# A change to a kernel

A Trainium2 kernel in raw Bass. Each change is traced through the code before it is run; then its result is given, and at the end why.

## The inputs

From the reference program:

~~~python
D_MODEL = 2048
BATCH = 1
SEQ = 512
DEPTH = 1
GRID_W = 64
CTX_LEN = 256
NORM_EPS = 1e-6
N_ADA = 6
D_LRU = D_MODEL // 2
LRU_HEADS = D_LRU // 128
LRU_BW = D_LRU // LRU_HEADS
CONV_W = 4
CONV_LEFT = 2
RGLRU_C = 8.0
D_POOL = D_MODEL // 4
POOL_WINDOWS = (2, 4, 8, 16)
N_POOL_GROUPS = len(POOL_WINDOWS)
POOL_GC = D_POOL // N_POOL_GROUPS
POOL_OUT_GC = D_MODEL // N_POOL_GROUPS
D_FOURIER = D_MODEL // 4
FOURIER_GROUPS = 4
FOURIER_GC = D_FOURIER // FOURIER_GROUPS
N_BRANCHES = 3
I_YA = D_LRU
I_XB = 2 * D_LRU
I_XC = I_XB + D_POOL
I_G = I_XC + D_FOURIER
D_IN = I_G + N_BRANCHES * D_MODEL
D_FF = ((8 * D_MODEL + 3 * 256 - 1) // (3 * 256)) * 256
kernel_name = "hybrid_gated_lru_pool_fourier_dit"
_drawn_inputs = setup_inputs
def setup_inputs(seed: int = 0) -> dict:
    key = jax.random.key(seed)
    ks = jax.random.split(key, 26)
    f32 = jnp.float32
    def nrm(k, shape, scale):
        return jax.random.normal(k, shape, f32) * scale
    a_init = jax.random.uniform(ks[15], (DEPTH, 2, D_LRU), f32, 0.9, 0.999) ** (1.0 / RGLRU_C)
    return {
        'x': nrm(ks[0], (BATCH, SEQ, D_MODEL), 1.0),
        'c': nrm(ks[1], (BATCH, D_MODEL), 1.0),
        'ctx': nrm(ks[2], (BATCH, CTX_LEN, D_MODEL), 1.0),
        'c_ctx': nrm(ks[3], (D_MODEL,), 1.0),
        'w_ada': nrm(ks[4], (DEPTH, D_MODEL, N_ADA * D_MODEL), 0.5 * D_MODEL ** -0.5),
        'b_ada': nrm(ks[5], (DEPTH, N_ADA * D_MODEL), 0.1),
        'norm1_g': 1.0 + nrm(ks[6], (DEPTH, D_MODEL), 0.05),
        'norm2_g': 1.0 + nrm(ks[7], (DEPTH, D_MODEL), 0.05),
        'w_in': nrm(ks[8], (DEPTH, D_MODEL, D_IN), D_MODEL ** -0.5),
        'conv_w': nrm(ks[9], (DEPTH, CONV_W, D_LRU), CONV_W ** -0.5),
        'conv_b': nrm(ks[10], (DEPTH, D_LRU), 0.02),
        'lru_wa': nrm(ks[11], (DEPTH, 2, LRU_HEADS, LRU_BW, LRU_BW), LRU_BW ** -0.5),
        'lru_ba': nrm(ks[12], (DEPTH, 2, LRU_HEADS, LRU_BW), 0.02),
        'lru_wx': nrm(ks[13], (DEPTH, 2, LRU_HEADS, LRU_BW, LRU_BW), LRU_BW ** -0.5),
        'lru_bx': nrm(ks[14], (DEPTH, 2, LRU_HEADS, LRU_BW), 0.02),
        'lru_lambda': jnp.log(a_init) - jnp.log1p(-a_init),
        'w_lru_out': nrm(ks[16], (DEPTH, D_LRU, D_MODEL), D_LRU ** -0.5),
        'w_pool': nrm(ks[17], (DEPTH, N_POOL_GROUPS, POOL_GC, POOL_OUT_GC), POOL_GC ** -0.5),
        'pool_scale': 1.0 + nrm(ks[18], (DEPTH, D_MODEL), 0.05),
        'w_fourier': nrm(ks[19], (DEPTH, D_FOURIER, D_MODEL), D_FOURIER ** -0.5),
        'b_gate': nrm(ks[20], (DEPTH, N_BRANCHES * D_MODEL), 0.02),
        'w_out': nrm(ks[21], (DEPTH, D_MODEL, D_MODEL), D_MODEL ** -0.5),
        'w_ffn_in': nrm(ks[22], (DEPTH, D_MODEL, 2 * D_FF), D_MODEL ** -0.5),
        'w_ffn_out': nrm(ks[23], (DEPTH, D_FF, D_MODEL), D_FF ** -0.5),
        'norm_f_g': 1.0 + nrm(ks[24], (D_MODEL,), 0.05),
    }
def setup_inputs(seed=0):
    import zlib
    import numpy as np
    out = dict(_drawn_inputs(seed))
    spreads = {}
    factors = {'norm2_g': 3.702, 'lru_ba': 55.615, 'lru_bx': 29.275, 'pool_scale': 7.342, 'b_gate': 8.0}
    for name, (base, spread) in spreads.items():
        noise = np.random.default_rng([zlib.crc32(name.encode()), seed]).standard_normal(out[name].shape)
        drawn = base * np.exp(spread * noise) if base else spread * noise
        out[name] = jnp.asarray(drawn.astype(out[name].dtype))
    for name, factor in factors.items():
        out[name] = (out[name] * factor).astype(out[name].dtype)
    return out
~~~

## The kernel

This version passes the check below. Parts that the changes do not touch are left out, as marked.

~~~python
from contextlib import ExitStack
import numpy as np
import concourse.bass as bass
from concourse import mybir
F32 = mybir.dt.float32
F32R = mybir.dt.float32r
ALU = mybir.AluOpType
ACT = mybir.ActivationFunctionType
ds = bass.ds
P = 128
D = 2048
T = 512
TC = 256
KT = D // P
GRID_W = 64
ROWS = T // GRID_W
D_LRU = D // 2
HEADS = D_LRU // P
I_YA, I_XB, I_G = D_LRU, 2 * D_LRU, 2 * D_LRU + D // 2
D_FF = ((8 * D + 3 * 256 - 1) // (3 * 256)) * 256
EPS = 1e-6
RGLRU_C = 8.0
TCAT = TC + T
PADX = TC + 5
# ... lines 25 to 30 stand in the diff
NWIN = NPAIR - 4
HK = KT // 2
TH = T // 2
ORDER = ("A11", "S2", "S1", "A22", "A12", "S3", "S4")
NG = NPAIR // 4
LAST = 3 * NG - 1
G_XA = 0
# ... lines 38 to 47 left out
C_BADA, C_N1, C_N2 = 0, 96, 112
C_BG, C_PS, C_CW, C_CB, C_NF = 128, 176, 192, 224, 232
C_BA, C_BX, C_LAM, C_C, C_CC = 248, 264, 280, 296, 312
NPRM = 328
PRM_ROWS = (128, 120, 80)
class Chain:
    def __init__(self, eng, sem):
        self.eng, self.sem, self.n, self.shift = eng, sem, 0, 0
    def link(self, ins):
        self.n += 1
        ins.then_inc(self.sem, 1)
        self.eng.wait_ge(self.sem, self.n + self.shift)
# ... lines 60 to 65 left out
def build(nc, x, c, ctx_in, c_ctx, w_ada, b_ada, norm1_g, norm2_g, w_in, conv_w, conv_b, lru_wa, lru_ba,
          lru_wx, lru_bx, lru_lambda, w_lru_out, w_pool, pool_scale, w_fourier, b_gate, w_out,
          w_ffn_in, w_ffn_out, norm_f_g, consts, dft, out, x_fm):
    with ExitStack() as stack:
# ... lines 70 to 79 left out
        def sb(name, region, shape, dt=F32, off=0):
            return nc.alloc_sbuf_tensor_at(name, [P, *shape], dt, offset=where[region] + off)
# ... lines 82 to 87 left out
        w_lo = sb("w_lo", "raw", [RING, UC, UN], F32R)
        w_hi = sb("w_hi", "hi", [RING, UC, UN], F32R)
# ... lines 90 to 92 left out
        out_tm = sb("out_tm", "u_hi", [4, D])
# ... lines 94 to 96 left out
        prm_rows = sb("prm_rows", "mix", [3, P], F32, 16 * kb)
        xcv = sb("xcv", "mix", [TCAT])
        la = sb("la", "mix", [2, TCAT], F32, 3 * kb)
        lb = sb("lb", "mix", [2, TCAT], F32, 9 * kb)
        lt = sb("lt", "mix", [2, TCAT], F32, 15 * kb)
        ld = sb("ld", "mix", [TCAT], F32, 21 * kb)
        lcs = sb("lcs", "mix", [TC], F32, 24 * kb)
        lh = sb("lh", "mix", [2, T], F32, 25 * kb)
        pw_a = sb("pw_a", "mix", [ROWS, 80], F32, 29 * kb)
# ... lines 106 to 111 stand in the diff
        v_f = sb("v_f", "yx", [KT, T])
        t_f = sb("t_f", "lru", [4, HK, TH])
        t_lo = sb("t_lo", "lru", [4, HK, TH], F32R)
        t_hi = sb("t_hi", "yx", [4, HK, TH], F32R)
        hid0 = sb("hid0", "ada", [2, 2, T])
        wf, wl, wh = ({}, {}), ({}, {}), {}
        for name, r0, o0, r1, o1 in (("A11", "mix", 0, "raw", 0), ("A12", "mix", 4, "raw", 4), ("S3", "mix", 8, "raw", 8),
                                     ("A22", "mix", 12, "raw", 12), ("S1", "mix", 16, "hi", 0), ("S2", "mix", 20, "mix", 20),
                                     ("S4", "mix", 24, "hi", 4)):
# ... lines 121 to 123 left out
        for name, r, o in (("A11", "mix", 28), ("S2", "pf", 0), ("S1", "pf", 4), ("A22", "ada", 8), ("A12", "ada", 0),
                           ("S3", "ada", 4), ("S4", "hi", 8)):
            wh[name] = sb(f"h_{name}", r, [HK, P], F32R, o * kb)
        hidb = sb("hidb", "hi", [2, T], F32, 12 * kb)
# ... lines 128 to 150 left out
        x_tok = sb("x_tok", "u_hi", [4, D])
        ctx_tok = sb("ctx_tok", "hi", [2, D])
        squares = sb("squares", "pf", [D])
# ... lines 154 to 158 left out
        cv32 = sb("cv32", "ada", [KT, 32])
        rstd_x = sb("rstd_x", "ada", [TCAT], F32, 2 * kb)
        diag = sb("diag", "ada", [6, P], F32, 5 * kb)
        ada_row = sb("ada_row", "ada", [2, 256], F32, 8 * kb)
# ... lines 163 to 168 left out
        ident, cs128, inv_cnt = const[:, 0:128], const[:, 128:384], const[:, 384:640]
        ones = misc("ones", [P])
        prm = misc("prm", [NPRM])
        cvec = misc("cvec", [KT, 2])
        mod1 = misc("mod1", [2, 2, KT])
        gsc1 = misc("gsc1", [2, KT])
# ... lines 175 to 177 left out
        lam = misc("lam", [6, 16])
        ssum = misc("ssum", [6])
        rstd = misc("rstd", [6])
# ... lines 181 to 183 left out
        eps_t = misc("eps_t", [1])
        spare = misc("spare", [1])
        main = stack.enter_context(nc.psum_tensor("main", [P, 4, 512], F32))
        aux = stack.enter_context(nc.psum_tensor("aux", [P, 4, 512], F32))
        aux_flat = aux[:, :, :].rearrange("p b n -> p (b n)")
        def sem(name):
            return stack.enter_context(nc.semaphore(name))
        unit_landed = [sem(f"unit_landed{s}") for s in range(RING)]
        const_landed = sem("const_landed")
        prm_landed = [sem(f"prm_landed{r}") for r in range(3)]
        tok_landed = [sem(f"tok_landed{s}") for s in range(6)]
        ada_landed = [sem(f"ada_landed{s}") for s in range(ADA_RING)]
# ... lines 196 to 201 left out
        hi_done, lo_done, unit_used = sem("hi_done"), sem("lo_done"), sem("unit_used")
        pair_free = [sem("pair_free0"), sem("pair_free1")]
        ctx_free = [sem("ctx_free0"), sem("ctx_free1")]
        act_chain, dve_chain = sem("act_chain"), sem("dve_chain")
        prm_turned, prm_ready = sem("prm_turned"), sem("prm_ready")
        cv_zeroed, cvec_ready = sem("cv_zeroed"), sem("cvec_ready")
        root_done, diag_done, rstd_spread = sem("root_done"), sem("diag_done"), sem("rstd_spread")
        raw_turned, raw_out = sem("raw_turned"), sem("raw_out")
        ada_used, row_out, row_turned, mod_out = sem("ada_used"), sem("row_out"), sem("row_turned"), sem("mod_out")
        u_aff, u_hi_done, u_lo_done = sem("u_aff"), sem("u_hi_done"), sem("u_lo_done")
        nabs_ready, z_ready, c2_ready = sem("nabs_ready"), sem("z_ready"), sem("c2_ready")
# ... lines 213 to 249 left out
        def landed(eng, base, per, i, u):
            eng.wait_ge(unit_landed[u % RING], (base // RING + u // RING + 1) * 16 + i * (16 * per // RING))
# ... lines 252 to 260 left out
        ada_t = w_ada[0].rearrange("(c p) n -> p c n", p=P)
# ... lines 262 to 268 left out
        hid_fm = nc.dram_tensor("hidden_feature_major", (P, NPAIR, T), F32, kind="Internal").ap()
        block = stack.enter_context(nc.Block())
        @block.sync
        def _(sp):
            def unit(base, per, i, u, src, raw_only=False):
                if not (base == 0 and u < RING and isinstance(i, int) and i == 0):
                    sp.wait_ge(unit_used, base + u - RING + 1 + i * per)
# ... lines 276 to 287 stand in the diff
                else:
                    q, j = u % 4, u // 4
                unit(0, 8, 0, u, in_t[:, UC * q:UC * q + UC, j * UN:j * UN + UN])
            sp.dma_start(const[:, :], consts).then_inc(const_landed, 16)
            for i in range(4):
                sp.dma_start(x_tok[:, i, :], x[0, P * i:P * i + P, :]).then_inc(tok_landed[i], 16)
            for i in range(2):
# ... lines 295 to 306 stand in the diff
                xa_unit(u)
            def window(h, hh, p, base, per, i, u0):
                if not isinstance(h, int) or h >= 2:
                    sp.wait_ge(gates_done, h * 2 - 2)
                sp.dma_start(gate_w[:, p, 0, :, :], lru_wa[0][:, ds(h, 1), :, :].rearrange("d h i j -> (h i) d j")).then_inc(gw_landed[p], 16)
                sp.dma_start(gate_w[:, p, 1, :, :], lru_wx[0][:, ds(h, 1), :, :].rearrange("d h i j -> (h i) d j")).then_inc(gw_landed[p], 16)
# ... lines 313 to 319 left out
            def mix(i):
                def gcols(branch):
                    return ds(i * UN + (I_G + branch * D), UN)
                u = 0
                for what in ("pool", "four", "lru"):
# ... lines 325 to 334 left out
                    elif what == "four":
                        src = four_t[:, :, ds(i // 2, 1), ds((i % 2) * UN, UN)]
                        unit(G_MIX, 16, i, u, src.rearrange("p c g n -> p c (g n)"))
                        u += 1
                    else:
                        for k in range(2):
                            src = lru_t[:, UC * k:UC * k + UC, ds(i // 2, 1), ds((i % 2) * UN, UN)]
# ... lines 342 to 355 left out
            def up(base, per, i, b):
                for g in range(4):
                    col = (g % 2) * D_FF + (g // 2) * UN
                    for k in range(4):
                        src = ffi_t[:, UC * k:UC * k + UC, ds(b * (2 * UN) + col, UN)]
                        unit(base, per, i, 4 * g + k, src)
            def wino_load(p, c, b, v):
                k0 = 0 if v in ("A11", "S3") else HK
                col = (D_FF if v in ("S3", "A22") else 0) + 4 * P
                sp.dma_start(wf[b][v][:, :, :], ffi_t[:, k0:k0 + HK, ds(p * P + col, P)]).then_inc(raw_landed[b][v], 16)
# ... lines 366 to 377 left out
            for g in range(2, 4):
                for k in range(4):
                    col = (g % 2) * D_FF + UN
# ... lines 381 to 383 left out
            for n, v in enumerate(("A11", "A12", "S3", "A22")):
                sp.wait_ge(unit_used, G_FF0 + 13 + n)
# ... lines 386 to 456 left out
            for t in range(4):
# ... lines 458 to 460 left out
                sp.dma_start(out[0, P * t:P * t + P, 12 * P:D], out_tm[:, t, 12 * P:D]).then_inc(out_stored, 16)
            sp.wait_ge(out_stored, 128)
        @block.scalar
        def _(act):
            chain = Chain(act, act_chain)
            def hi(base, per, i, u):
                landed(act, base, per, i, u)
                act.activation(w_hi[:, u % RING], w_raw[:, u % RING], ACT.Copy).then_inc(hi_done, 1)
# ... lines 469 to 472 left out
                    (2, 48, c, 16), (2, 64, c_ctx, 16)]
            for r, first, src, n in rows:
                if len(src.shape) == 1:
                    src = src.rearrange("(a b) -> a b", b=P)
                elif len(src.shape) == 3:
                    src = src.rearrange("d h b -> (d h) b")
# ... lines 479 to 484 stand in the diff
                act.activation(cv32[:, :, v], prm[:, col:col + 16], ACT.Silu)
            for v, col in enumerate((C_C, C_CC)):
                ins = act.activation(cvec[:, :, v], prm[:, col:col + 16], ACT.Silu)
# ... lines 488 to 516 stand in the diff
            hi(0, 8, 0, 9)
            xa_out(0, 0)
            xa_out(0, 1)
            for u in range(8, 16):
                hi(0, 8, 0, u + 2)
                if u % 4 == 3:
                    xa_out(1, u // 4 - 2)
            def decay(h, d):
                hd = d * 8 + h
                act.wait_ge(gates_done, h * 2 + d + 1)
                act.activation(la[:, d, :], aux_flat[:, 256:1024], ACT.Tanh, bias=prm_h(C_BA, d, h), scale=0.5)
                act.activation(lb[:, d, :], aux_flat[:, 1280:2048], ACT.Tanh, bias=prm_h(C_BX, d, h), scale=0.5).then_inc(tanh_done, 1)
                act.wait_ge(tanh_done, h * 2 + d + 1)
                cc = c2[:, ds(hd, 1)]
                act.activation(lt[:, d, :], la[:, d, :], ACT.Tanh, bias=cc, scale=cc)
                act.activation(la[:, d, :], la[:, d, :], ACT.Exp, bias=cc, scale=cc).then_inc(decay_done, 1)
            def prm_h(col, d, h):
                return prm[:, ds(h + (col + 8 * d), 1)]
            def roots(h):
                for d in range(2):
                    act.wait_ge(q_done, h * 2 + d + 1)
                    act.activation(lt[:, d, :], lt[:, d, :], ACT.Sqrt, scale=-0.25).then_inc(root_q, 1)
# ... lines 539 to 541 left out
            def product_hi(h):
                act.wait_ge(prod_done, h + 1)
                act.activation(act_r[:, ds(h, 1), 0, :], act_f[:, ds(h, 1), 1, :], ACT.Copy).then_inc(act_hi, 1)
            def window(h, hh, p, base, per, i, u0, first=False):
# ... lines 546 to 559 left out
                act.wait_ge(unit_used, base + u0 + 4 + i * per)
                act.activation(yx[:, ds(h * 2, 2), :], main[:, 2 * p:2 * p + 2, :], ACT.Copy).then_inc(pair_free[p], 1)
# ... lines 562 to 568 left out
            def chunk_out(t):
# ... lines 570 to 573 left out
                act.activation(xcs[:, t % 2, :, :], main[:, 2 * p:2 * p + 2, :].rearrange("p b (g n) -> p (b g) n", n=256),
                               ACT.Copy).then_inc(pair_free[p], 1)
            def ada2(i, cc):
                q = cc % 2
                act.wait_ge(ada2_used[q], i * 8 + cc // 2)
                act.dma_start(ada2_pc[:, q, :], ada_t[:, cc, ds(i * 1024 + 2 * D, 1024)]).then_inc(ada2_landed[q], 16)
            def branch_gate(i, u, used):
                k = (3, 8, 13).index(u)
                branch = (1, 2, 0)[k]
                act.wait_ge(unit_used, used)
# ... lines 584 to 587 left out
                for n in range(2):
                    ins = act.activation(gate[:, n, :], main[:, n, :], ACT.Sigmoid,
                                         bias=prm[:, ds(i * 2 + (C_BG + 16 * branch + n), 1)])
                ins.then_inc(pair_free[0], 1)
            def mixed_hi(k):
                act.activation(u_hi[:, k, :], mixed[:, k, :], ACT.Copy).then_inc(m_hi, 1)
            def mix(i, u0=0, last=False):
# ... lines 595 to 605 left out
                if last:
                    act.wait_ge(gate_used, 14)
                    act.wait_ge(unit_used, G_OUT - 2)
# ... lines 609 to 629 left out
            for g in range(4):
                act.wait_ge(four_done, g + 1)
                act.activation(four_hi[:, g, :], four_f[:, g, :], ACT.Copy).then_inc(four_hi_done, 1)
# ... lines 633 to 637 left out
            def out_steps(i, first=False, last=False):
                for u in range(8):
# ... lines 640 to 644 left out
                    if u == 3 or (u == 7 and not last):
# ... lines 646 to 651 left out
                        act.activation(dst[:, :, :], mixed[:, rows, :], ACT.Square).then_inc(sq_done, 1)
# ... lines 653 to 660 left out
            act.activation(sq[:, 0, :], mixed[:, 14, :], ACT.Square).then_inc(sq_done, 1)
            act.wait_ge(pair_free[1], Q_OUT // 2 + 4)
            act.activation(sq[:, 1, :], mixed[:, 15, :], ACT.Square).then_inc(sq_done, 1)
            act.dma_start(x1_fm[:, 14:16, :], mixed[:, 14:16, :]).then_inc(x1_stored, 16)
            act.wait_ge(ms_ready, 1)
            act.activation(rmid[:, :], aux[:, 2, 0:4], ACT.Sqrt, bias=eps_t[:, :], scale=1.0 / D).then_inc(rms_ready, 1)
            for k in range(KT):
                act.wait_ge(v_aff, k + 1)
                act.activation(u_hi[:, k, :], v_f[:, k, :], ACT.Identity, bias=mod2[:, 16 + k:17 + k]).then_inc(v_hi, 1)
# ... lines 670 to 672 left out
            def silu_pair(pr, used):
                act.wait_ge(unit_used, G_FF0 + used)
                act.wait_ge(pair_free[1], Q_FF0 // 2 + pr)
                act.activation(gate[:, :, :], main[:, 0:2, :], ACT.Silu).then_inc(pair_free[0], 1)
            def split_t(j):
                act.wait_ge(t_sum, 4)
                act.wait_ge(v_lo, KT)
                act.activation(t_hi[:, j, :, :], t_f[:, j, :, :], ACT.Copy).then_inc(t_hi_done, 1)
            def half_bank(b, j):
                return (aux, main)[b][:, j, 0:TH]
            def split(p, c, b, v, first=False):
# ... lines 684 to 686 left out
                elif v == "S4":
                    act.wait_ge(unit_used, G_FF0 + 16)
                elif v in ("A12", "S3"):
                    act.wait_ge(hid0_stored[("A12", "S3").index(v)], 16)
                if v[0] == "A":
                    act.wait_ge(raw_landed[b][v], c * 16 + 16)
                else:
                    act.wait_ge(w_sum, p * 4 + ("S1", "S3", "S2", "S4").index(v) + 1)
                act.activation(wh[v][:, :, :], wf[b][v][:, :, :], ACT.Copy).then_inc(w_hi_done, 1)
# ... lines 696 to 701 left out
            def period(p, c, cn, b, first=False, last=False, extra=None):
# ... lines 703 to 710 left out
                act.activation(pa, half_bank(b, 0), ACT.Copy).then_inc(a_done, 1)
# ... lines 712 to 717 left out
                act.activation(pb, half_bank(b, 2), ACT.Copy).then_inc(b_done, 1)
# ... lines 719 to 744 left out
            def hidden_hi(c, b, prev):
# ... lines 746 to 748 left out
                act.activation(hb_h[b][:, :, :], hb_f[b][:, :, :], ACT.Copy).then_inc(b_hi, 1)
            def down_hi(c, b, u):
                n = 3 * b + u
                act.wait_ge(bw_landed[n], c * 16 + 16)
                act.activation(bw_h[n][:, :, :], bw_f[n][:, :, :], ACT.Copy).then_inc(b_hi, 1)
# ... lines 754 to 772 left out
            def squares_out(q0):
                for u in range(3):
# ... lines 775 to 778 left out
                    act.activation(dst[:, :, :], x1b[u][:, :, :], ACT.Square).then_inc(sq2_done, 1)
# ... lines 780 to 785 left out
            def fin_evac(q):
                act.wait_ge(fin_turned, q + 1)
                act.activation(out_tm[:, :, (2 * q + 1) * P:(2 * q + 2) * P],
                               main[:, 3, :].rearrange("p (t f) -> p t f", f=P), ACT.Copy).then_inc(fin_out_a, 1)
# ... lines 790 to 807 left out
            for h in range(2):
                cols = slice(h * TH, h * TH + TH)
                for j in range(4):
                    k = 12 + j
                    act.wait_ge(x2_ready, 4 * h + j + 1)
                    act.activation(sqt[:, j, cols], x1b[j // 2][:, j % 2, cols], ACT.Square).then_inc(sqt_done, 1)
                    act.activation(x_fin[j // 2][:, j % 2, cols], x1b[j // 2][:, j % 2, cols], ACT.Copy,
                                   scale=prm[:, C_NF + k:C_NF + k + 1]).then_inc(xt_ready, 1)
                act.wait_ge(ms2_ready, h + 1)
                ms = (main[:, 0, 0:2], main[:, 2, 0:2])[h]
                act.activation(rfin[:, 2 * h:2 * h + 2], ms, ACT.Sqrt, bias=eps_t[:, :], scale=1.0 / D).then_inc(rms2_ready, 1)
                act.wait_ge(rfin_ready, h + 1)
                act.wait_ge(tail_turned, h + 1)
                for t in range(2):
                    src = main[:, 2 + t, :] if h == 0 else main[:, t, :]
                    act.activation(out_tm[:, 2 * h + t, 12 * P:D], src, ACT.Copy,
                                   scale=rfin[:, 2 * h + t:2 * h + t + 1]).then_inc(new_scaled, 1)
        @block.tensor
        def _(pe):
# ... lines 827 to 832 left out
            def unit(base, per, i, u, p, moving, first, last, half=None):
                pe.wait_ge(lo_done, splits(base, per, i, u))
                for n in range(2):
                    for cc in range(UC):
                        h, l = moving(cc)
                        ins = triple(main[:, 2 * p + n, :], u % RING, cc, n, h, l,
                                     first and cc == 0, last and cc == UC - 1)
                    if half and n == 0:
                        ins.then_inc(half, 1)
# ... lines 842 to 855 stand in the diff
                for q in range(4):
                    if i:
                        pe.wait_ge(raw_out, 4 * i + q - 3)
                    for a in range(4):
# ... lines 860 to 898 stand in the diff
                dst = aux[:, 0, P * i:P * i + P] if i < 4 else aux[:, 1, P * (i - 4):P * (i - 3)]
# ... lines 900 to 917 stand in the diff
                for k in range(4):
                    u = 8 + 4 * j + k
                    pe.wait_ge(lo_done, u + 1)
                    for n in range(2):
                        for cc in range(UC):
                            ins = xa_step(u % RING, cc, UC * k + cc, j, n)
                    ins.then_inc(unit_used, 1)
            def gates(h, hh, p, d):
                pe.wait_ge(gw_landed[p], hh * 32 + 32)
# ... lines 927 to 932 stand in the diff
                    ins = pe.matmul(aux[:, 2 * ty + 1, :], w, xcv[:, TC:TCAT], start=True, stop=True)
                ins.then_inc(gates_done, 1)
            def window(h, hh, p, base, per, i, u0):
                pe.wait_ge(pair_free[p], hh + 2)
                for k in range(4):
# ... lines 938 to 945 stand in the diff
                window(i * 2 + 2, i + 1, 0, G_YX + 4, 8, i, 4)
            window(7, 3, 1, G_YX + 28, 4, 0, 0)
            def channels(t):
                p = (Q_FOUR + 1 + t) % 2
                pe.wait_ge(pair_free[p], (Q_FOUR + 1 + t) // 2)
                for g in range(4):
                    ins = pe.matmul(main[:, 2 * p + g // 2, (g % 2) * 256:(g % 2) * 256 + 256],
                                    yx[:, 12 + g, t * P:t * P + P], cs128, start=True, stop=True)
                ins.then_inc(chunk_ready, 1)
            def tokens(t):
# ... lines 956 to 958 left out
                for g in range(4):
                    pe.matmul(aux[:, g, 0:NCOS], xcs[:, t % 2, g, 0:P], dft_t[:, t, 0:NCOS], start=(t == 0), stop=False)
                    ins = pe.matmul(aux[:, g, NCOS:T], xcs[:, t % 2, g, P:2 * P], dft_t[:, t, NCOS:T], start=False, stop=(t == 3))
# ... lines 962 to 972 left out
            def mix(i, first=False):
                u = 0
                for j, what in enumerate(("g", "pool", "g", "four", "g", "lru")):
# ... lines 976 to 986 left out
                    elif what == "pool":
# ... lines 988 to 992 left out
                        ins.then_inc(unit_used, 1)
# ... lines 994 to 1031 left out
            pe.matmul(aux[:, 1, :], ones[:, :], diag2[:, :, :].rearrange("p t n -> p (t n)"), start=True, stop=True).then_inc(mid_spread, 1)
# ... lines 1033 to 1038 left out
            def up_first():
                for p in range(2):
                    pe.wait_ge(pair_free[p], Q_FF0 // 2)
                for k in range(3):
                    pe.wait_ge(lo_done, splits(G_FF0, 16, 0, 2 * k + 1))
                    for c in range(UC):
                        pe.wait_ge(v_lo, UC * k + c + 1)
                        for p in range(2):
# ... lines 1047 to 1049 left out
                            if c == UC - 1:
                                ins.then_inc(unit_used, 1)
# ... lines 1052 to 1155 left out
            def half_tile(h, j):
                u, n = j // 2, j % 2
                cols = slice(h * TH, h * TH + TH)
# ... lines 1159 to 1194 left out
            for j in range(4):
                ins = tail_turn(0, j, main[:, 2:4, :])
# ... lines 1197 to 1200 left out
            mean_old(main[:, 2, 0:2], 1)
            pe.wait_ge(rms2_ready, 1)
            for j in range(3):
                tail_turn(1, j, main[:, 0:2, :])
            mean_new(main[:, 2, 0:2], 1)
            tail_turn(1, 3, main[:, 0:2, :]).then_inc(tail_turned, 1)
        @block.vector
        def _(dve):
            chain = Chain(dve, dve_chain)
            link = chain.link
            def lo(base, per, i, u):
                s = u % RING
                dve.wait_ge(hi_done, splits(base, per, i, u))
                dve.tensor_tensor(w_lo[:, s], w_raw[:, s], w_hi[:, s].bitcast(F32), ALU.subtract).then_inc(lo_done, 1)
# ... lines 1215 to 1229 stand in the diff
                    dve.tensor_copy(dst, main[:, q, :].rearrange("p (a b) -> p a b", b=P)).then_inc(raw_out, 1)
# ... lines 1231 to 1236 stand in the diff
            link(dve.reciprocal(den, den))
            link(dve.tensor_tensor(s1, den, z, ALU.mult))
            link(dve.tensor_tensor(s2, s1, s1, ALU.mult))
            link(dve.tensor_scalar(poly, s2, 1.0 / 15, None, ALU.mult))
            for k in (13, 11, 9, 7, 5, 3):
                link(dve.scalar_tensor_tensor(poly, poly, 1.0 / k, s2, ALU.add, ALU.mult))
            link(dve.scalar_tensor_tensor(poly, poly, 1.0, s1, ALU.add, ALU.mult))
            link(dve.tensor_scalar(lam[:, 0, :], lam[:, 0, :], 0.0, None, ALU.max))
            link(dve.scalar_tensor_tensor(poly, poly, 2.0, lam[:, 0, :], ALU.mult, ALU.add))
            dve.tensor_scalar(c2[:, :], poly, 1e-20, -RGLRU_C / 2, ALU.max, ALU.mult).then_inc(c2_ready, 1)
            dve.wait_ge(rstd_spread, 1)
            dve.tensor_copy(rstd_x[:, 0:T], aux[:, 0, :])
            link(dve.tensor_copy(rstd_x[:, T:TCAT], aux[:, 1, 0:TC]))
            for u in range(2):
                lo(0, 8, 0, u)
            def u_scale(k):
                dve.scalar_tensor_tensor(u_f[:, k, :], x_raw[:, k, :], gsc1[:, 0, k:k + 1], rstd_x[:, 0:T],
                                         ALU.mult, ALU.mult).then_inc(u_aff, 1)
                dve.scalar_tensor_tensor(ctx_f[:, k, :], ctx_f[:, k, :], gsc1[:, 1, k:k + 1], rstd_x[:, T:TCAT],
                                         ALU.mult, ALU.mult).then_inc(u_aff, 1)
            def u_low(k):
                for v, (f, l, h) in enumerate(((u_f, u_lo, u_hi), (ctx_f, ctx_lo, ctx_hi))):
# ... lines 1259 to 1293 stand in the diff
            lo(0, 8, 0, 9)
            xa_out(0, 0)
            xa_out(0, 1)
            for u in range(8, 16):
                lo(0, 8, 0, u + 2)
                if u % 4 == 3:
                    xa_out(1, u // 4 - 2)
            def conv(h):
                row = ds(h, 1)
                def tap(k):
                    return prm[:, ds(h + (C_CW + 8 * k), 1)]
                if not isinstance(h, int) or h:
                    dve.wait_ge(gated, h * 2)
                for k in range(4):
                    for a, b, n in ((0, 0, TC), (TC, PADX - 2, T)):
                        src = pad[:, row, b + k:b + k + n].rearrange("p o n -> p (o n)")
# ... lines 1310 to 1317 left out
            def mid(h):
                for d in range(2):
# ... lines 1320 to 1322 left out
                    dve.scalar_tensor_tensor(lt[:, d, :], ld[:, :], 1.0, lt[:, d, :], ALU.add, ALU.mult).then_inc(q_done, 1)
            def gate_input(h):
                for d in range(2):
                    dve.wait_ge(tanh_done, h * 2 + d + 1)
                    dve.scalar_tensor_tensor(lb[:, d, :], lb[:, d, :], 1.0, xcv[:, :], ALU.add, ALU.mult).then_inc(gated, 1)
            def final(h):
# ... lines 1329 to 1340 left out
                dve.tensor_tensor(pad[:, ds(h, 1), 0:T].rearrange("p o n -> p (o n)"), lh[:, 0, :], lh[:, 1, :], ALU.add).then_inc(lru_done, 1)
            def product(h):
                dve.wait_ge(lru_done, h + 1)
                dve.wait_ge(gelu_done, h + 1)
                dve.tensor_tensor(act_f[:, ds(h, 1), 1, :], pad[:, ds(h, 1), 0:T], yx[:, ds(h, 1), :], ALU.mult).then_inc(prod_done, 1)
# ... lines 1346 to 1362 left out
            for j in range(2):
                dve.wait_ge(pair_free[j], 2)
                dve.wait_ge(ctx_free[j], 2)
# ... lines 1366 to 1373 left out
            def pool_group(g):
# ... lines 1375 to 1380 left out
                src, dst, n = pw_a, pw_b, 80
                for k in range(g + 1):
                    n -= 1 << k
                    link(dve.tensor_tensor(dst[:, :, 0:n], src[:, :, 0:n], src[:, :, (1 << k):(1 << k) + n], ALU.add))
                    src, dst = dst, src
# ... lines 1386 to 1410 left out
            def merge(i, u):
                k = (4, 9, 15).index(u)
                dst = mixed[:, ds(i * 2, 2), :]
                dve.wait_ge(unit_used, i * 16 + (G_MIX + u + 1))
# ... lines 1415 to 1421 left out
                else:
                    dve.tensor_tensor(gate[:, :, :], main[:, 2:4, :], gate[:, :, :], ALU.mult).then_inc(pair_free[1], 1)
# ... lines 1424 to 1426 left out
                    dve.tensor_tensor(dst, dst, gate[:, :, :], ALU.add).then_inc(gate_used, 1)
# ... lines 1428 to 1479 left out
            def out_steps(i, first=False, last=False):
                for u in range(8):
# ... lines 1482 to 1489 left out
                    if u % 4 == 1 and not first:
                        dve.wait_ge(sq_done, i * 2 + j)
                        dve.wait_ge(sq_added, i * 2 + (j - 2))
                        dve.tensor_tensor(sq_acc[:, :, :], sq_acc[:, :, :], sq[:, :, :], ALU.add).then_inc(sq_added, 1)
                    if u % 4 == 3:
# ... lines 1495 to 1498 left out
                        dve.wait_ge(unit_used, i * 8 + (G_OUT + u + 1))
# ... lines 1500 to 1512 left out
            def v_scale(k):
                dve.scalar_tensor_tensor(v_f[:, k, :], mixed[:, k, :], gsc2[:, k:k + 1], aux[:, 1, :],
                                         ALU.mult, ALU.mult).then_inc(v_aff, 1)
            v_scale(0)
            for k in range(KT):
# ... lines 1518 to 1520 left out
                dve.scalar_tensor_tensor(u_lo[:, k, :], v_f[:, k, :], mod2[:, 16 + k:17 + k],
                                         u_hi[:, k, :].bitcast(F32), ALU.add, ALU.subtract).then_inc(v_lo, 1)
# ... lines 1523 to 1525 left out
            def token_sum(j):
# ... lines 1527 to 1531 left out
                for k in range(HK):
                    shift = dsh[:, k:k + 1] if j == 2 else mod2[:, 16 + HK + k:17 + HK + k]
                    src = v_f[:, HK + k, 0:TH] if j == 3 else v_f[:, HK + k, TH:T]
# ... lines 1535 to 1540 left out
            def hidden_pair(pr):
                dve.wait_ge(unit_used, G_FF0 + 8 * pr + 8)
                dve.wait_ge(pair_free[0], Q_FF0 // 2 + pr + 1)
                dve.tensor_tensor(hid0[:, pr, :, :], gate[:, :, :], main[:, 2:4, :], ALU.mult).then_inc(pair_free[1], 1)
# ... lines 1545 to 1697 left out
            for h in range(2):
                cols = slice(h * TH, h * TH + TH)
# ... lines 1700 to 1747 left out
~~~

## The check

Each version is built for the chip and then run in the instruction-level simulator with its race detector on. The run must end, and the outputs must be finite and agree with the reference within bounds. A version can fail by a data race, a semaphore race, a deadlock, NaN or inf, wrong values, a read of memory that it has not written, or a refusal by the build. The simulator fills memory that was never written with NaN and refuses most reads of bytes that still belong to an earlier tile. The race detector takes semaphore waits and drains, with what follows from them, as order. Queue order serves between TensorE's matmuls and transposes, except in the row-tile case below; on another engine it does not order a compute instruction's write after an earlier compute instruction's read, whatever the distance. It also counts as data races, when nothing orders them, two engines on one PSUM bank and 32-partition quadrant, reads included; two matmuls from different row tiles of one tiling mode into one bank and quadrant; and two Pool instructions in which different Q7 cores both read or both write the same 16 partitions, the cores being counted from each operand's start partition. A wait on an engine's compute instruction covers its earlier compute instructions. Most reads of SBUF or PSUM bytes last written under another tensor's name are refused, padding included.

## Change 1, to the kernel above

~~~diff
--- before.py
+++ after.py
@@ -25,6 +25,9 @@
 NCOS = T // 2 + 1
 RING = 4
 ADA_RING = 4
+RANGES = ((0, 2), (2, 4), (6, 4), (10, 4), (14, 2))
+PIECES = [(r, m) for r, (k0, nk) in enumerate(RANGES) for m in range(2 * nk)]
+RANGE_END = [2 * (k0 + nk) for k0, nk in RANGES]
 UC = 4
 UN = 256
 NPAIR = D_FF // P
@@ -106,6 +109,7 @@
         pw_b = sb("pw_b", "mix", [ROWS, 80], F32, 25 * kb)
         mixed = sb("mixed", "mix", [KT, T])
         ada_pc = sb("ada_pc", "lru", [ADA_RING, 2, 2, 512])
+        ada_pq = sb("ada_pq", "lru", [ADA_RING, 4, 2, 256])
         pad = sb("pad", "lru", [HEADS, 1024])
         act_f = sb("act_f", "lru", [HEADS, 2, T])
         act_r = sb("act_r", "lru", [HEADS, 2, T], F32R)
@@ -276,12 +280,16 @@
                 dst = w_raw[:, u % RING, 0, :] if raw_only else w_raw[:, u % RING, :, :]
                 sp.dma_start(dst, src).then_inc(unit_landed[u % RING], 16)
             def ada_piece(n):
-                q, m = n // 8, n % 8
+                r, m = PIECES[n]
+                k0, nk = RANGES[r]
                 if n >= ADA_RING:
                     sp.wait_ge(ada_used, n - ADA_RING + 1)
                 for t in range(2):
-                    src = ada_t[:, 2 * m:2 * m + 2, t * D + q * 512:t * D + q * 512 + 512]
-                    sp.dma_start(ada_pc[:, n % ADA_RING, :, t, :], src).then_inc(ada_landed[n % ADA_RING], 16)
+                    if nk == 4:
+                        src, dst = ada_t[:, 2 * m:2 * m + 2, t * D + P * k0:t * D + P * k0 + 512], ada_pc[:, n % ADA_RING, :, t, :]
+                    else:
+                        src, dst = ada_t[:, 4 * m:4 * m + 4, t * D + P * k0:t * D + P * k0 + 256], ada_pq[:, n % ADA_RING, :, t, :]
+                    sp.dma_start(dst, src).then_inc(ada_landed[n % ADA_RING], 16)
             def xa_unit(u):
                 if u < 8:
                     q, j = u // 2, u % 2
@@ -295,12 +303,10 @@
                 sp.dma_start(ctx_tok[:, i, :], ctx_in[0, P * i:P * i + P, :]).then_inc(tok_landed[4 + i], 16)
             for n in range(32):
                 ada_piece(n)
-                if n == 3:
-                    for u in range(RING):
-                        xa_unit(u)
-                if n in (18, 26):
-                    xa_unit(n // 4)
-                    xa_unit(n // 4 + 1)
+                if n in (1, 6, 22, 30):
+                    first = 2 * (1, 6, 22, 30).index(n)
+                    xa_unit(first)
+                    xa_unit(first + 1)
             sp.wait_ge(raw_out, 16)
             sp.dma_start(x_fm, x_raw[:, :, :]).then_inc(x_stored, 16)
             for u in range(8, 16):
@@ -479,6 +485,13 @@
                 else:
                     src = src.rearrange("d (a b) -> (d a) b", b=P)
                 act.dma_start(prm_rows[first:first + n, r, :], src).then_inc(prm_landed[r], 16)
+            def root(i):
+                act.wait_ge(tok_landed[i], 16)
+                tok = x_tok[:, i, :] if i < 4 else ctx_tok[:, i - 4, :]
+                chain.link(act.activation(squares[:, :], tok, ACT.Square, accum_out=ssum[:, i:i + 1]))
+                act.activation(rstd[:, i:i + 1], ssum[:, i:i + 1], ACT.Sqrt, bias=eps_t[:, :], scale=1.0 / D).then_inc(root_done, 1)
+            for i in range(3):
+                root(i)
             act.wait_ge(prm_ready, 1)
             act.wait_ge(cv_zeroed, 1)
             for v, col in enumerate((C_C, C_CC)):
@@ -488,29 +501,27 @@
             ins.then_inc(cvec_ready, 1)
             act.wait_ge(nabs_ready, 1)
             act.activation(lam[:, 2, :], lam[:, 1, :], ACT.Exp).then_inc(z_ready, 1)
-            for i in range(6):
-                act.wait_ge(tok_landed[i], 16)
-                tok = x_tok[:, i, :] if i < 4 else ctx_tok[:, i - 4, :]
-                chain.link(act.activation(squares[:, :], tok, ACT.Square, accum_out=ssum[:, i:i + 1]))
-                act.activation(rstd[:, i:i + 1], ssum[:, i:i + 1], ACT.Sqrt, bias=eps_t[:, :], scale=1.0 / D).then_inc(root_done, 1)
+            for i in range(3, 6):
+                root(i)
             act.wait_ge(raw_turned, 24)
             for u in range(2):
                 hi(0, 8, 0, u)
-            for q in range(4):
-                act.wait_ge(ada_used, 8 * q + 8)
-                if q >= 2:
-                    act.wait_ge(row_turned, q - 1)
-                act.activation(ada_row[:, q % 2, :], aux[:, 2, 0:256], ACT.Copy).then_inc(row_out, 1)
-                for k in range(4 * q, 4 * q + 4):
+            for r, (k0, nk) in enumerate(RANGES):
+                act.wait_ge(ada_used, RANGE_END[r])
+                if r >= 2:
+                    act.wait_ge(row_turned, r - 1)
+                act.activation(ada_row[:, r % 2, 0:64 * nk], aux[:, 2, 0:64 * nk], ACT.Copy).then_inc(row_out, 1)
+                for k in range(k0, k0 + nk):
                     act.wait_ge(u_aff, 2 * k + 1)
                     act.activation(u_hi[:, k, :], u_f[:, k, :], ACT.Identity, bias=mod1[:, 0, 0, k:k + 1]).then_inc(u_hi_done, 1)
                     act.wait_ge(u_aff, 2 * k + 2)
                     act.activation(ctx_hi[:, k, :], ctx_f[:, k, :], ACT.Identity, bias=mod1[:, 1, 0, k:k + 1]).then_inc(u_hi_done, 1)
-                if q < 3:
-                    hi(0, 8, 0, 2 * q + 2)
-                    hi(0, 8, 0, 2 * q + 3)
+                if r in (0, 2, 3):
+                    u = 2 * (0, 2, 3).index(r) + 2
+                    hi(0, 8, 0, u)
+                    hi(0, 8, 0, u + 1)
             def xa_out(i, j):
-                act.wait_ge(unit_used, 8 if i == 0 else 8 + 4 * j + 4)
+                act.wait_ge(unit_used, 7 + j if i == 0 else 8 + 4 * j + 4)
                 act.activation(pad[:, 4 * i + 2 * j:4 * i + 2 * j + 2, PADX:PADX + T], main[:, 2 * j:2 * j + 2, :],
                                ACT.Copy).then_inc(pair_free[j], 1)
             hi(0, 8, 0, 8)
@@ -842,14 +853,13 @@
                 ins.then_inc(unit_used, 1)
             def u_of(k):
                 return lambda cc: (u_hi[:, UC * k + cc, :], u_lo[:, UC * k + cc, :])
-            pe.wait_ge(const_landed, 16)
-            col = 0
-            for r, n in enumerate(PRM_ROWS):
-                pe.wait_ge(prm_landed[r], 16 * (3, 5, 5)[r])
-                ins = pe.transpose(main[:, 0, col:col + n], prm_rows[0:n, r, :], ident[0:n, 0:n])
-                col += n
-            ins.then_inc(prm_turned, 1)
-            pe.wait_ge(prm_ready, 1)
+            def turn_params():
+                col = 0
+                for r, n in enumerate(PRM_ROWS):
+                    pe.wait_ge(prm_landed[r], 16 * (3, 5, 5)[r])
+                    ins = pe.transpose(aux[:, 3, col:col + n], prm_rows[0:n, r, :], ident[0:n, 0:n])
+                    col += n
+                ins.then_inc(prm_turned, 1)
             def turn_tile(i):
                 tok = x_tok[:, i, :] if i < 4 else ctx_tok[:, i - 4, :]
                 pe.wait_ge(tok_landed[i], 16)
@@ -860,39 +870,48 @@
                         ins = pe.transpose(main[:, q, a * P:a * P + P], tok[:, (4 * q + a) * P:(4 * q + a + 1) * P], ident)
                     ins.then_inc(raw_turned, 1)
             def ada_piece(n):
-                q, m = n // 8, n % 8
+                r, m = PIECES[n]
+                k0, nk = RANGES[r]
                 pe.wait_ge(ada_landed[n % ADA_RING], 32 * (n // ADA_RING + 1))
-                if m == 0 and q:
-                    pe.wait_ge(row_out, q)
-                for kk in range(2):
-                    k = 2 * m + kk
+                if m == 0 and r:
+                    pe.wait_ge(row_out, r)
+                cols = 64 * nk
+                for kk in range(8 // nk):
+                    k = 8 // nk * m + kk
                     for j in range(4):
-                        ins = pe.matmul(aux[32 * j:32 * j + 32, 2, 0:256], cv32[:, k, :],
-                                        ada_pc[:, n % ADA_RING, kk, j // 2, (j % 2) * 256:(j % 2) * 256 + 256],
+                        pc = ada_pc if nk == 4 else ada_pq
+                        ins = pe.matmul(aux[32 * j:32 * j + 32, 2, 0:cols], cv32[:, k, :],
+                                        pc[:, n % ADA_RING, kk, j // 2, (j % 2) * cols:(j % 2) * cols + cols],
                                         start=(k == 0), stop=(k == KT - 1))
                 ins.then_inc(ada_used, 1)
-            def turn_row(q):
-                pe.wait_ge(row_out, q + 1)
-                if q:
-                    pe.wait_ge(mod_out, q)
-                for t in range(2):
-                    ins = pe.transpose(aux[:, 3, t * P:t * P + P], ada_row[:, q % 2, t * P:t * P + P], ident)
+            def turn_row(r):
+                pe.wait_ge(row_out, r + 1)
+                if r:
+                    pe.wait_ge(mod_out, r)
+                for t in range(RANGES[r][1] // 2):
+                    ins = pe.transpose(aux[:, 3, t * P:t * P + P], ada_row[:, r % 2, t * P:t * P + P], ident)
                 ins.then_inc(row_turned, 1)
             def xa_step(slot, c, k, j, n):
                 s, e = k == 0, k == KT - 1
                 triple(main[:, 2 * j + n, :], slot, c, n, u_hi[:, k, :], u_lo[:, k, :], s, e)
                 return triple(aux[:, j, n * TC:n * TC + TC], slot, c, n, ctx_hi[:, k, :], ctx_lo[:, k, :], s and n == 0, e, True)
-            def xa_early(k):
+            def xa_half(k, j):
                 q, c = k // 4, k % 4
                 if c == 0:
-                    pe.wait_ge(lo_done, 2 * q + 2)
+                    pe.wait_ge(lo_done, 2 * q + j + 1)
                 pe.wait_ge(u_lo_done, 2 * k + 2)
-                for j in range(2):
-                    for n in range(2):
-                        ins = xa_step((2 * q + j) % RING, c, k, j, n)
-                    if c == 3:
-                        ins.then_inc(unit_used, 1)
-            for i in range(6):
+                for n in range(2):
+                    ins = xa_step((2 * q + j) % RING, c, k, j, n)
+                if c == 3:
+                    ins.then_inc(unit_used, 1)
+            def early(r, *which):
+                for i in which:
+                    xa_half(RANGES[r][0] + i // 2, i % 2)
+            pe.wait_ge(const_landed, 16)
+            for i in range(3):
+                turn_tile(i)
+            turn_params()
+            for i in range(3, 6):
                 turn_tile(i)
             for i in range(6):
                 pe.wait_ge(diag_done, i + 1)
@@ -900,18 +919,44 @@
                 ins = pe.matmul(dst, ones[:, :], diag[:, i, :], start=True, stop=True)
             ins.then_inc(rstd_spread, 1)
             pe.wait_ge(cvec_ready, 1)
-            for m in range(8):
-                ada_piece(m)
-            for q in range(1, 4):
-                for m in range(8):
-                    ada_piece(8 * q + m)
-                    if m == 0:
-                        turn_row(q - 1)
-                    if 3 <= m < 7:
-                        xa_early(4 * (q - 1) + m - 3)
+            for n in range(4):
+                ada_piece(n)
+            ada_piece(4)
+            turn_row(0)
+            ada_piece(5)
+            for m in range(4):
+                ada_piece(6 + m)
+                early(0, m)
+            ada_piece(10)
+            ada_piece(11)
+            ada_piece(12)
+            turn_row(1)
+            ada_piece(13)
+            for m in range(6):
+                ada_piece(14 + m)
+                early(1, m)
+            ada_piece(20)
+            turn_row(2)
+            early(1, 6)
+            ada_piece(21)
+            early(1, 7)
+            for m in range(6):
+                ada_piece(22 + m)
+                early(2, m)
+            ada_piece(28)
             turn_row(3)
-            for k in range(12, 16):
-                xa_early(k)
+            early(2, 6)
+            ada_piece(29)
+            early(2, 7)
+            ada_piece(30)
+            early(3, 0)
+            ada_piece(31)
+            early(3, 1)
+            turn_row(4)
+            early(3, *range(2, 8))
+            for j in range(2):
+                for k in (14, 15):
+                    xa_half(k, j)
             for j in range(2):
                 pe.wait_ge(pair_free[j], 1)
                 pe.wait_ge(ctx_free[j], 1)
@@ -927,6 +972,9 @@
                 pe.wait_ge(conv_done, h + 1)
                 if not isinstance(h, int) or h or d:
                     pe.wait_ge(tanh_done, h * 2 + d)
+                else:
+                    for j in range(2):
+                        pe.wait_ge(ctx_free[j], 2)
                 for ty in range(2):
                     w = gate_w[:, p, ty, d, :]
                     pe.matmul(aux[:, 2 * ty, TC:2 * TC], w, xcv[:, 0:TC], start=True, stop=True)
@@ -938,8 +986,6 @@
                     unit(base, per, i, u0 + k, p, u_of(k), k == 0, k == 3)
                     if k in (1, 2):
                         gates(h, hh, p, k - 1)
-            for j in range(2):
-                pe.wait_ge(ctx_free[j], 2)
             window(0, 0, 0, G_YX, 4, 0, 0)
             with pe.Fori(0, 3) as i:
                 window(i * 2 + 1, i, 1, G_YX + 4, 8, i, 0)
@@ -1215,15 +1261,7 @@
             dve.memset(ones[:, :], 1.0)
             dve.memset(cv32[:, :, :], 0.0).then_inc(cv_zeroed, 1)
             link(dve.memset(eps_t[:, :], EPS))
-            dve.wait_ge(prm_turned, 1)
-            dve.tensor_copy(prm[:, :], main[:, 0, 0:NPRM]).then_inc(prm_ready, 1)
-            dve.wait_ge(prm_ready, 1)
-            for col in (C_BA, C_BX):
-                link(dve.tensor_scalar(prm[:, col:col + 16], prm[:, col:col + 16], 0.5, None, ALU.mult))
-            lam_p = prm[:, C_LAM:C_LAM + 16]
-            link(dve.tensor_scalar(lam[:, 0, :], lam_p, -1.0, None, ALU.mult))
-            dve.tensor_tensor(lam[:, 1, :], lam[:, 0, :], lam_p, ALU.min).then_inc(nabs_ready, 1)
-            for i in range(6):
+            def raw_tile(i):
                 for q in range(4):
                     dve.wait_ge(raw_turned, 4 * i + q + 1)
                     dst = x_raw[:, 4 * q:4 * q + 4, P * i:P * i + P] if i < 4 else ctx_f[:, 4 * q:4 * q + 4, P * (i - 4):P * (i - 3)]
@@ -1231,6 +1269,18 @@
                 dve.wait_ge(root_done, i + 1)
                 link(dve.reciprocal(rstd[:, i:i + 1], rstd[:, i:i + 1]))
                 dve.tensor_scalar(diag[:, i, :], ident, rstd[:, i:i + 1], None, ALU.mult).then_inc(diag_done, 1)
+            for i in range(3):
+                raw_tile(i)
+            dve.wait_ge(prm_turned, 1)
+            dve.tensor_copy(prm[:, :], aux[:, 3, 0:NPRM]).then_inc(prm_ready, 1)
+            dve.wait_ge(prm_ready, 1)
+            for col in (C_BA, C_BX):
+                link(dve.tensor_scalar(prm[:, col:col + 16], prm[:, col:col + 16], 0.5, None, ALU.mult))
+            lam_p = prm[:, C_LAM:C_LAM + 16]
+            link(dve.tensor_scalar(lam[:, 0, :], lam_p, -1.0, None, ALU.mult))
+            dve.tensor_tensor(lam[:, 1, :], lam[:, 0, :], lam_p, ALU.min).then_inc(nabs_ready, 1)
+            for i in range(3, 6):
+                raw_tile(i)
             dve.wait_ge(z_ready, 1)
             z, den, s1, s2, poly = lam[:, 2, :], lam[:, 3, :], lam[:, 3, :], lam[:, 4, :], lam[:, 5, :]
             link(dve.tensor_scalar(den, z, 2.0, None, ALU.add))
@@ -1259,35 +1309,36 @@
                     dve.wait_ge(u_hi_done, 2 * k + v + 1)
                     dve.scalar_tensor_tensor(l[:, k, :], f[:, k, :], mod1[:, v, 0, k:k + 1], h[:, k, :].bitcast(F32),
                                              ALU.add, ALU.subtract).then_inc(u_lo_done, 1)
-            for q in range(4):
-                dve.wait_ge(row_turned, q + 1)
-                turned = aux[:, 3, 0:256].rearrange("p (t ty h c) -> p ty h t c", t=2, ty=2, h=2)
+            for r, (k0, nk) in enumerate(RANGES):
+                dve.wait_ge(row_turned, r + 1)
+                turned = aux[:, 3, 0:64 * nk].rearrange("p (t ty h c) -> p ty h t c", t=nk // 2, ty=2, h=2)
                 for v in range(2):
                     for ty in range(2):
-                        first = C_BADA + 16 * ty + 4 * q
-                        ins = dve.tensor_tensor(mod1[:, v, ty, 4 * q:4 * q + 4].rearrange("p (h t) -> p h t", t=2),
+                        first = C_BADA + 16 * ty + k0
+                        ins = dve.tensor_tensor(mod1[:, v, ty, k0:k0 + nk].rearrange("p (h t) -> p h t", h=2),
                                                 turned[:, ty, :, :, v],
-                                                prm[:, first:first + 4].rearrange("p (h t) -> p h t", t=2), ALU.add)
+                                                prm[:, first:first + nk].rearrange("p (h t) -> p h t", h=2), ALU.add)
                 ins.then_inc(mod_out, 1)
-                dve.wait_ge(mod_out, q + 1)
+                dve.wait_ge(mod_out, r + 1)
                 for v in range(2):
-                    ins = dve.scalar_tensor_tensor(gsc1[:, v, 4 * q:4 * q + 4], mod1[:, v, 1, 4 * q:4 * q + 4], 1.0,
-                                                   prm[:, C_N1 + 4 * q:C_N1 + 4 * q + 4], ALU.add, ALU.mult)
+                    ins = dve.scalar_tensor_tensor(gsc1[:, v, k0:k0 + nk], mod1[:, v, 1, k0:k0 + nk], 1.0,
+                                                   prm[:, C_N1 + k0:C_N1 + k0 + nk], ALU.add, ALU.mult)
                 link(ins)
-                u_scale(4 * q)
-                for k in range(4 * q, 4 * q + 4):
-                    if k % 4 < 3:
+                u_scale(k0)
+                for k in range(k0, k0 + nk):
+                    if k + 1 < k0 + nk:
                         u_scale(k + 1)
                     u_low(k)
-                if q < 3:
-                    lo(0, 8, 0, 2 * q + 2)
-                    lo(0, 8, 0, 2 * q + 3)
+                if r in (0, 2, 3):
+                    u = 2 * (0, 2, 3).index(r) + 2
+                    lo(0, 8, 0, u)
+                    lo(0, 8, 0, u + 1)
             dve.wait_ge(ada_used, 32)
             dve.memset(pad[:, :, 0:2], 0.0)
             dve.memset(pad[:, :, 2 + TC:PADX], 0.0)
             link(dve.memset(pad[:, :, PADX + T:PADX + T + 1], 0.0))
             def xa_out(i, j):
-                dve.wait_ge(unit_used, 8 if i == 0 else 8 + 4 * j + 4)
+                dve.wait_ge(unit_used, 7 + j if i == 0 else 8 + 4 * j + 4)
                 dve.tensor_copy(pad[:, 4 * i + 2 * j:4 * i + 2 * j + 2, 2:2 + TC],
                                 aux[:, j, :].rearrange("p (n t) -> p n t", t=TC)).then_inc(ctx_free[j], 1)
             lo(0, 8, 0, 8)
~~~

### Trace

1. The diff, in its order.
- `RANGES`, `PIECES`, `RANGE_END`: five channel-tile ranges replace four.
- `ada_pq`: a second name over the bytes of `ada_pc` in "lru".
- SP `ada_piece`: pieces shaped by range; `xa_unit` pairs issued at n = 1, 6, 22, 30.
- ACT: `root(i)` defined; roots 0 to 2 moved ahead of `act.wait_ge(prm_ready, 1)`; the q loop becomes an r loop; `xa_out(0, j)` waits for 7 + j.
- PE: `turn_params` writes aux bank 3 after three tiles; pieces, rows and xa halves are reordered; the `ctx_free` wait moves into `gates`.
- DVE: `raw_tile` 0 to 2 precede the parameter copy; mod1/gsc1 slices follow the ranges.

2. Piece counts. `2 * nk` gives 4, 8, 8, 8, 4, which is 32. `RANGE_END` is 4, 12, 20, 28, 32, matching the cumulative counts that ACT waits for. PE issues 0-5, 6-9, 10-13, 14-19, 20, 21, 22-27, 28-31: all 32 in order.

3. Is the piece shape right? One slot holds 2·2·512 = 2048 floats in `ada_pc` and 4·2·256 = 2048 in `ada_pq`, so the slots coincide. For nk = 2, k = 4m + kk runs 0 to 15; for nk = 4, k = 2m + kk does. PE picks `pc` by the same nk as SP, so each read uses the name last written. A rewrite of slot n % 4 waits `ada_used` n - 3. This closes.

4. Is the modulation unpacked correctly? For nk = 2, matmul j gives 128 columns for tile k0 + j % 2. One transpose yields columns (ty h c) = 2·2·32 = 128 with t = 1, and `"p (h t) -> p h t", h=2` places h at k0 + h. For nk = 4, t = 2 and the tile is k0 + 2h + t, as before. The values are right.

5. Rows. `ada_row[:, r % 2]` is rewritten at r ≥ 2 after `row_turned` r - 1, which covers row r - 2. `turn_row(r)` waits `mod_out` r before rewriting bank 3. For r = 0 the earlier contents are the parameters; PE passes `cvec_ready`, ACT raised it after `prm_ready`, and DVE's copy raised that. Piece m = 0 of range r waits `row_out` r before it reuses bank 2. No open access is left.

6. Parameters in PSUM: 128 + 120 + 80 = 328 columns fit in 512. `prm_rows` lies in "mix" at 16 KiB and is now read after raw tiles 0 to 2 start landing in `x_raw`. The region of `x_raw` is in left-out lines, so an overlap cannot be settled here.

7. Could the new order deadlock? Units 0,1 go out after piece 1 and units 2,3 after piece 6. For units 4,5 at n = 22 SP needs `unit_used` 1, 2. PE gives these at tile 3, `early(1, 2)` and `early(1, 3)`, after pieces 16 and 17, already issued. For units 6,7 at n = 30 it needs 3, 4, from tile 7 after pieces 24 and 25. PE needs `lo_done` 3 at tile 4, after DVE's r = 0 work; 5 at tile 8 (`early(2, 4)`), after r = 2; 7 at tile 12, after `turn_row(4)`, with `lo(6)` after r = 3. Every producer lies earlier, so the cycle is absent.

8. The last halves run j = 0 for tiles 14, 15, then j = 1. Unit 6 raises `unit_used` to 7 and unit 7 raises it to 8. `xa_out(0, 0)` at 7 reads main banks 0, 1 and aux bank 0, while PE writes main 2, 3 and aux 1. The banks are disjoint. `pad` overlays `ada_pc`; all 32 pieces precede on PE.

9. `ctx_free`: the first `gates` call (h = 0, d = 0) waits both for 2 before any aux write, and `unit` writes only main. The relocated wait still covers the first write.

10. The moved roots. What stood before them on ACT: `wait_ge(prm_ready, 1)`, `wait_ge(cv_zeroed, 1)`, `wait_ge(nabs_ready, 1)`. Now `root(0)` follows the parameter DMAs and waits only for `tok_landed[0]` and ACT's own chain. `tok_landed[0]` is raised by an SP load issued before any SP wait in the printed code, so it carries no DVE progress.

11. What does `root(0)` read? `x_tok` is ordered by `tok_landed`. `ssum` is ordered by `chain.link`. The Sqrt also has `bias=eps_t[:, :]`. Its writer is DVE: `link(dve.memset(eps_t[:, :], EPS))`. That memset increments `dve_chain`, on which only DVE waits in the printed lines. Before, the path was the memset, DVE's own link wait, the parameter copy with `prm_ready`, and ACT's wait. Now `prm_ready` is waited for after root 2.

12. Could another edge order it? `act_chain` is ACT's own. `cv_zeroed` is raised by the memset before that of `eps_t`, and its wait comes later than `root(2)` anyway. PE's `raw_turned` does not reach ACT there. Four lines before the tail of the `rows` list are left out. Thirteen parameter DMAs (3 + 5 + 5) need list entries, and the two printed ones leave eleven for those lines, so a wait there is improbable but unseen. The Trainium skill's architecture page says engines run in parallel and synchronize only through semaphores; ACT's bias read and DVE's write therefore have no order. The token load probably takes longer than the memset, so the value may be right, but that timing is no edge for a race detector.

13. The other moved readers. DVE's `raw_tile(0)` needs `root_done` 1, which ACT now gives without needing `prm_ready`, so that pairing does not hang. `ident` is reached through `raw_turned`, after PE's `const_landed` wait. `ones` and `cv32` are read by PE only after `diag_done` and `cvec_ready`.

14. Weighing. The piece layout, rings, PSUM banks and progress all trace cleanly. The possible `prm_rows` overlap rests on unseen lines. The fault on printed lines is the unordered access to `eps_t` between DVE's memset and ACT's first Sqrt, independent of schedule and met near the start. The forecast is a reported data race.

Verdict before the run: it fails with a data race (chance of passing: 6 in 100).

### Result

The version failed with a data race.

~~~text
RaceCondition: Single-core race (core 0)
READ(eps_t_189) without proper synchronization with prior op WRITE(eps_t_189) which is DVE instruction #3, but this READ is only synchronized with DVE instructions through #0.
Prior Instruction I-8934 : DVE Memset out=[dt.float32@eps_t_189_set:[[1, 128], [1, 1]]] mode=Const constant=897988541  update:S[dve_chain]++1
Current Instruction I-1239 : ACT Activation wait:S[act_chain]>=1 out=[dt.float32@rstd_185_set:[[6, 128], [1, 1]]] in=[dt.float32@ssum_184_set:[[6, 128], [1, 1]], dt.float32@eps_t_189_set:[[1, 128], [1, 1]], 0.00048828125, 0] func=ActivationFunctionType.Sqrt  update:S[root_done]++1
~~~

## Trying a fix

Step 11 found this: `eps_t_189`, written by DVE instruction #3, is read by the Sqrt of `root(0)`, synchronized with DVE only through #0. ACT needs a wait covering that memset before root 0; `cv_zeroed` serves once its memset comes last, without awaiting parameters.

~~~diff
--- before.py
+++ after.py
@@ -491,8 +491,8 @@
                 chain.link(act.activation(squares[:, :], tok, ACT.Square, accum_out=ssum[:, i:i + 1]))
                 act.activation(rstd[:, i:i + 1], ssum[:, i:i + 1], ACT.Sqrt, bias=eps_t[:, :], scale=1.0 / D).then_inc(root_done, 1)
+            act.wait_ge(cv_zeroed, 1)
             for i in range(3):
                 root(i)
             act.wait_ge(prm_ready, 1)
-            act.wait_ge(cv_zeroed, 1)
             for v, col in enumerate((C_C, C_CC)):
                 act.activation(cv32[:, :, v], prm[:, col:col + 16], ACT.Silu)
@@ -1260,6 +1260,6 @@
                 dve.tensor_tensor(w_lo[:, s], w_raw[:, s], w_hi[:, s].bitcast(F32), ALU.subtract).then_inc(lo_done, 1)
             dve.memset(ones[:, :], 1.0)
+            link(dve.memset(eps_t[:, :], EPS))
             dve.memset(cv32[:, :, :], 0.0).then_inc(cv_zeroed, 1)
-            link(dve.memset(eps_t[:, :], EPS))
             def raw_tile(i):
                 for q in range(4):
~~~

The `cv_zeroed` wait now precedes every root, and its memset follows that of `eps_t`, so one count orders both. The printed DVE lines reach that memset without needing ACT, and the chain count is unchanged, so no hang is expected. The remaining risk is a second fault: `prm_rows` may share bytes with `x_raw`, whose placement is left out. Its offset of 16 KiB makes that less likely, and a pass is favoured. Chance of passing: 82 in 100.

The patched version passed the check.

The pass confirms that the memset and all six roots are now ordered, and no second fault appeared under the check; the patched version was not run on a chip. The patch cures the fault and keeps the whole change. It gives up one overlap: roots 0 to 2 now also wait for the `cv32` memset, which they do not read. The two hunks were tested only together. The 16 KiB offset of `prm_rows` was no argument against an overlap: `x_raw` holds 16 tiles of 512 floats, which is 32 KiB per partition, so a placement at the start of "mix" would have covered it.

## Why change 1 failed

In the kernel before the change these lines were ordered: DVE's own link wait preceded the copy that raised `prm_ready`, and ACT waited for that before any root. The deciding rule comes from the Trainium skill's architecture page: engines run in parallel and synchronize only through semaphores. A chip therefore has the same hazard. The token load may hide it in time, but nothing guarantees that.

The trace in hindsight. The forecast before the run was right. The deciding steps are 10, 11 and 12. Memsets 1, 2 and 3 write `ones`, `cv32` and `eps_t`, so `cv_zeroed` was raised one memset too early to serve by a moved wait alone. Step 12 leaned on unprinted lines of the parameter list; the message's "through #0" settles that no wait there covered any DVE instruction. Step 6 left open whether `x_raw` overlaps `prm_rows`; the patched version keeps that layout and order, and the check did not object.

To carry over. When a block is moved ahead of a semaphore wait, list every operand of the moved instructions, constant bias tiles included, and find for each the wait, direct or through another engine, that still covers its writer; for an output, earlier readers must be covered too. A semaphore raised by the instruction just before that writer does not cover it.
